# A change to a kernel

A Trainium2 kernel in raw Bass. Each change is traced through the code before it is run; then its result is given, and at the end why.

## The inputs

From the reference program:

~~~python
D_MODEL = 1024
BATCH = 1
SEQ = 512
DEPTH = 2
CHUNK = 64
N_A_LAYERS = DEPTH // 2
N_B_LAYERS = DEPTH - N_A_LAYERS
GMLP_BLOCK = 128
GMLP_WIDTH = D_MODEL
GMLP_GROUPS = 8
GMLP_GROUP_DIM = GMLP_WIDTH // GMLP_GROUPS
ATTN_HEADS = 16
HEAD_DIM = D_MODEL // ATTN_HEADS
LEFT_CHUNKS = 8
BAND_CHUNKS = LEFT_CHUNKS + 1
BAND = BAND_CHUNKS * CHUNK
REL_CLIP = 256
FFN_HIDDEN = 4 * D_MODEL
RMS_EPS = 1e-6
LN_EPS = 1e-5
NEG_INF = -1e30
DEPTH_2 = 1
Q_BLOCK = 128
ROPE_THETA = 10000.0
EPS = 1e-6
GN_EPS = 1e-5
NEG_BIG = -1e30
A_HEADS = 8
A_HEAD_DIM = 64
IDX_HEADS = 8
IDX_DIM = 64
TOPK_MAX = 256
A_WIDTH = A_HEADS * A_HEAD_DIM
R_HEADS = 4
R_QK_DIM = 128
R_V_DIM = 256
R_WIDTH = R_HEADS * R_V_DIM
D_FF = 2816
PLE_DIM = 256
IN_WIDTH = sum(IN_SPLITS)
_drawn_inputs = setup_inputs
def setup_inputs(seed=0):
    out = dict(first_inputs(seed))
    for name, value in second_inputs(seed + 1).items():
        if name != "x":
            out[name + "_2"] = value
    return out
def setup_inputs(seed=0):
    import zlib
    import numpy as np
    out = dict(_drawn_inputs(seed))
    spreads = {}
    factors = {'a_ln_b': 6.324,
     'ffn1_norm_2': 8.0,
     'mix_norm_2': 4.918,
     'ret_gn_2': 8.0,
     'ffn2_norm_2': 8.0,
     'ple_norm_2': 64.0,
     'p_2': 3.166,
     'w_ple_gate_2': 4.689,
     'w_ple_proj_2': 3.167}
    for name, (base, spread) in spreads.items():
        noise = np.random.default_rng([zlib.crc32(name.encode()), seed]).standard_normal(out[name].shape)
        drawn = base * np.exp(spread * noise) if base else spread * noise
        out[name] = __import__('jax').numpy.asarray(drawn.astype(out[name].dtype))
    for name, factor in factors.items():
        out[name] = (out[name] * factor).astype(out[name].dtype)
    return out
~~~

## The kernel

This version passes the check below. Parts that the changes do not touch are left out, as marked.

~~~python
from contextlib import ExitStack, contextmanager
import concourse.bass as bass
from concourse import mybir
F32 = mybir.dt.float32
F32R = mybir.dt.float32r
I32 = mybir.dt.int32
ALU = mybir.AluOpType
ACT = mybir.ActivationFunctionType
AX = mybir.AxisListType.X
P = 128
SEQ = 512
D = 1024
DT = D // P
TT = SEQ // P
SLOTS = 4
UNIT = DT * P
CH = 64
HD = 64
FFN_A = 4096 // P
FFN_B = 2816 // P
NEG = -1e30
TAKEN = -3e38
TWO_PI = 6.283185307179586
TWO_PI_1 = 6.28125
TWO_PI_2 = 507.0 / 2 ** 18
TWO_PI_3 = TWO_PI - TWO_PI_1 - TWO_PI_2
PI_DOWN = 3.1415925
ROUND = 12582912.0
(G_MIX0, G_MIX0_OUT, G_FFN0, G_FFN0_OUT, G_MIX1, G_MIX1_OUT, G_FFN1, G_FFN1_OUT, G_KV,
 G_B_FFN1, G_B_MIX, G_B_FFN2, G_B_PLE, G_B_FINAL, G_RET) = range(15)
C_EPS6, C_EPS5, C_INV64, C_SIGN64, C_INV128, C_SIGN128 = range(6)
def groups_of(tiles):
    return [min(DT, tiles - g) for g in range(0, tiles, DT)]
PRODUCTS = (("gmlp_v", 8), ("gmlp_u", 8), ("gmlp_out", 8), ("ffn_a0", 2 * FFN_A),
            ("att_v", 8), ("att_kq", 16), ("att_out", 8), ("ffn_a1", 2 * FFN_A),
            ("ffn_b1", 2 * FFN_B + 8 * len(groups_of(FFN_B))), ("mix_heads", 11), ("ret_qk", 8), ("ret_v", 8),
            ("ret_gate", 8), ("merge_a", 8), ("merge", 24), ("mix_out", 8), ("ffn_b2", 2 * FFN_B + 8 * len(groups_of(FFN_B))),
            ("ple", 16))
FIRST = {name: sum(n for _, n in PRODUCTS[:k]) for k, (name, _) in enumerate(PRODUCTS)}
UNITS = sum(n for _, n in PRODUCTS)
def weight_plan():
    full = UNIT
    last = groups_of(FFN_B)[-1] * P
    wide_b = 2 * FFN_B + 8 * (len(groups_of(FFN_B)) - 1)
    plan = [((FIRST["ffn_b1"] + wide_b) // 4, [full] * 4), (2, [last] * 4),
            ((FIRST["merge"] - FIRST["mix_heads"]) // 4, [full] * 4), (1, [full] * 3),
            (2, [full, full // 2, full] * 4),
            ((8 + wide_b) // 4, [full] * 4), (2, [last] * 4),
            (4, [full, full // 4] * 2)]
    assert sum(n * len(c) for n, c in plan) == UNITS
# ... lines 51 to 57 stand in the diff
PAIRS = 4
def weight_slot(u):
    for first, end, zero in WIDE:
        if first <= u < end:
            return (u - zero) % (2 * SLOTS)
    out = FIRST["mix_out"]
    if u >= out:
        return u % SLOTS + SLOTS * ((u - out) // SLOTS % 2)
    return u % SLOTS
def slot_before(u):
    return next((v for v in range(u - 1, max(-1, u - 3 * SLOTS), -1) if weight_slot(v) == weight_slot(u)
                 and (weight_slot(u) < SLOTS or u - v == 2 * SLOTS)), None)
def bank_of(u):
    return 7 if u in SPARE else u % SLOTS
class Count:
    def __init__(self, sem, n=0):
        self.sem, self.n, self.terms = sem, n, []
    def now(self, back=0):
        value = self.n - back
        for i, per in self.terms:
            if per:
                value = i * per + value
        return value
    def next(self, k=1):
        self.n += k
        return self.now()
@contextmanager
def loop(eng, times, counts):
    counts = [(c, per) for c, per in counts if per]
    starts = [c.n for c, _ in counts]
    with eng.Fori(0, times) as i:
        for c, per in counts:
            c.terms.append((i, per))
        yield i
    for (c, per), start in zip(counts, starts):
        assert c.n - start == per, (c.sem, c.n - start, per)
        c.terms.pop()
        c.n = start + times * per
def program(nc, xT, weights, gains, cols, lng, lnb, bs, wsT, rel, pos, ident_d, decay, pT, out):
    with ExitStack() as ctx:
        def at(name, kb, shape, dt=F32):
            return nc.alloc_sbuf_tensor_at(name, shape, dt, offset=16512 + int(kb * 1024))
        H = at("H", 0, [P, DT, SEQ])
        M = at("M", 16, [P, DT, SEQ])
        VT = at("VT", 16, [P, TT, D])
        MGL = at("MGL", 80, [P, DT, SEQ], F32R)
        XH = at("XH", 32, [P, DT, SEQ], F32R)
        XL = at("XL", 48, [P, DT, SEQ], F32R)
        ANG = at("ANG", 196, [P, 2, SEQ])
        HH = at("HH", 64, [P, DT, SEQ], F32R)
        HL = at("HL", 80, [P, DT, SEQ], F32R)
        LNG = at("LNG", 64, [P, D])
        LNB = at("LNB", 68, [P, D])
        BS = at("BS", 72, [P, DT, P])
        WST = at("WST", 76, [P, DT, P])
        AQIQ = at("AQIQ", 64, [P, 8, SEQ])
        AK = at("AK", 80, [P, SEQ])
        IK = at("IK", 82, [P, SEQ])
        AVW = at("AVW", 84, [P, TT, P])
        SC = at("SC", 86, [P, 1280])
        MK = at("MK", 91, [P, 1280])
        GT = at("GT", 72, [P, 4, SEQ])
        DECAY = at("DECAY", 188, [P, 4, SEQ])
        YN = at("YN", 196, [P, TT, 256])
        RH = at("RH", 144, [P, DT, SEQ], F32R)
        RL = at("RL", 16, [P, TT, D], F32R)
        GA0 = at("GA0", 72, [P, 4, SEQ])
        GA1 = at("GA1", 176, [P, 4, SEQ])
        MT = at("MT", 188, [P, 4, SEQ])
        RAW = at("RAW", 96, [P, SLOTS, UNIT])
        WH = at("WH", 112, [P, SLOTS, UNIT], F32R)
        WL = at("WL", 128, [P, SLOTS, UNIT], F32R)
# ... lines 130 to 150 left out
        SS = at("SS", 184, [P, SEQ])
        RI = at("RI", 186, [P, SEQ])
        PROB = at("PROB", 188, [P, 2, 2, SEQ])
        PROBT = at("PROBT", 196, [P, 2, SEQ])
        NMX = at("NMX", 203.875, [P, 4])
        SUMX = at("SUMX", 203.90625, [P, 4])
        RECX = at("RECX", 203.9375, [P, 4])
        ROT = at("ROT", 188, [P, 4, SEQ])
        POS = at("POS", 200, [P, SEQ], I32)
        IDENT = at("IDENT", 202, [P, P])
        ONES = at("ONES", 202.5, [P, P])
        GAIN = at("GAIN", 203, [P, 15 * DT])
        COL = at("COL", 203.5, [P, 8])
        RT = at("RT", 203.5625, [P, 8])
        TOP = at("TOP", 203.8125, [P, 8])
        BN = at("BN", 204, [P, TT, 2, 6])
        MV = at("MV", 204.25, [P, TT, 2])
        SD = at("SD", 204.3125, [P, 4])
        RSD = at("RSD", 204.375, [P, 4])
        COS64, SIN64, COS128, SIN128 = (ROT[:, n, :] for n in range(4))
        PS = ctx.enter_context(nc.psum_tensor("PS", [P, 8, SEQ], F32))
        def sem(name):
            return ctx.enter_context(nc.semaphore(name))
        landed = [sem(f"weights_landed{n}") for n in range(SLOTS)]
        high_split = sem("weights_high_split")
        weights_split = sem("weights_split")
        units_done = sem("units_done")
        evacuated = sem("evacuated")
        pool_go, act_go, dve_go = sem("pool_go"), sem("act_go"), sem("dve_go")
        in_const, in_gmlp = sem("in_const"), sem("in_gmlp")
        in_x = [sem(f"in_x{t}") for t in range(DT)]
        in_pos, in_decay, in_p = sem("in_pos"), sem("in_decay"), sem("in_p")
        in_bias = [sem(f"in_bias{a}") for a in range(2)]
        out_written = sem("out_written")
        ones_set = sem("ones_set")
        x_ready = sem("x_parts_ready")
        h_ready = sem("hidden_parts_ready")
        residual = sem("residual_ready")
        sq_ready = sem("squares_ready")
        ss_ready = sem("square_sum_ready")
        xh_ready = sem("high_ready")
        stat_ready = sem("stat_ready")
        root_ready = sem("root_ready")
        ri_ready = sem("rinv_ready")
        spread_ready, ri_copied = sem("rinv_spread"), sem("rinv_copied")
        to_act, act_out = sem("to_act"), sem("act_out")
        dve_self, act_self = sem("dve_self"), sem("act_self")
        v_normed, gate_done, gate_read = sem("v_normed"), sem("gate_done"), sem("gate_read")
        s_done2, x_done, e_done = sem("pair_scores_done"), sem("pair_biased"), sem("pair_exp_done")
        p_done, t_done2, pt_done = sem("pair_probs_ready"), sem("pair_transposed"), sem("pair_probs_t_ready")
        pv_done2, o_high, o_low = sem("pair_values_done"), sem("pair_high_ready"), sem("pair_low_ready")
        avw_done, index_ready = sem("avw_transposed"), sem("index_inputs_ready")
        index_done, relu_done, index_added = sem("index_done"), sem("relu_done"), sem("index_added")
        turned, rotated = sem("rotation_cosine_done"), sem("rotated")
        scores_masked, work_copied = sem("index_scores_masked"), sem("top_work_copied")
        ret_s, ret_p = sem("ret_scores_done"), sem("ret_decayed")
        ret_y, ret_mv, ret_sd = sem("ret_y_done"), sem("ret_variance"), sem("ret_root")
        ret_n, ret_t = sem("ret_normed"), sem("ret_transposed")
        ret_g, ret_c = sem("ret_gate_ready"), sem("ret_gated")
        ret_high, ret_low = sem("ret_high_ready"), sem("ret_low_ready")
        sums_inverted, first_scaled = sem("sparse_sums_inverted"), sem("sparse_first_scaled")
        ya_high, ya_low = sem("sparse_high_ready"), sem("sparse_low_ready")
        ga_ready, gb_ready = sem("merge_gate_a_ready"), sem("merge_gate_b_ready")
        merged, mg_high, mg_low = sem("merged"), sem("merged_high_ready"), sem("merged_low_ready")
        def gain(g, t):
            return GAIN[:, g * DT + t:g * DT + t + 1]
        def col(c):
            return COL[:, c:c + 1]
        def merge_gate(f):
            return GA0[:, f, :] if f < 4 else GA1[:, f - 4, :]
        def swapped(n):
            return T[:, n % 2 * 2 + 1, :] if n < 10 else PS[:, 4 + n % 2, :]
        def ret_bank(c):
            return (7, 1)[c]
        def kq_bank(n):
            return 2 + n % 2 + (4 if n < FIRST["att_kq"] + 2 else 0)
        def n_of(t):
            return P * (t + 1)
        def off(t):
            return P * (t * (t + 1) // 2)
        widths = unit_widths()
        def weights_of(u):
            k = weight_slot(u)
            if k < SLOTS:
                return WH[:, k, :], WL[:, k, :]
            high = WLA[:, k - SLOTS, :] if u < 24 else \
                WHB[:, k - SLOTS, :] if 116 <= u < 120 else WH2[:, k - SLOTS, :]
            low = WLB[:, k - SLOTS, :] if 116 <= u < 120 else WLX[k - SLOTS] if 124 <= u < 128 else                 WL2[:, k - SLOTS, :]
            return high, low
        def pool_splits(u):
            return u >= UNITS or any(first <= u < end for first, end in POOL_RANGES)
        block = ctx.enter_context(nc.Block())
        @block.sync
        def _(sp):
            split = Count(weights_split)
            u = column = 0
            for times, widths in weight_plan():
                per = sum(widths)
                def body(i):
                    c = column
                    for s, w in enumerate(widths):
                        slot = (u + s) % SLOTS
                        sp.wait_ge(weights_split, split.next())
                        src = weights[:, c:c + w] if i is None else weights[:, bass.ds(i * per + c, w)]
                        sp.dma_start(RAW[:, slot, 0:w], src).then_inc(landed[slot], 16)
                        c += w
                if times == 1:
                    body(None)
                else:
                    with loop(sp, times, [(split, len(widths))]) as i:
                        body(i)
                u += times * len(widths)
                column += times * per
            sp.wait_ge(out_written, 16 * DT)
        @block.gpsimd
        def _(pool):
            pool.sem_inc(weights_split, SLOTS)
            nc.gpsimd.memset(ONES[:], 1.0).then_inc(ones_set, 1)
            pool.wait_ge(ones_set, 1)
            def split_units(u, n, step=0):
                for v in range(u, u + n):
                    w = widths[v]
                    raw = RAW[:, v % SLOTS, 0:w]
                    high, low = weights_of(v)
                    pool.wait_ge(landed[v % SLOTS], 16 * (v // SLOTS + 1) + step * 16)
                    if v == FIRST["att_out"] + SLOTS:
                        pool.wait_ge(units_done, FIRST["att_out"] + SLOTS)
                    elif slot_before(v) is not None:
                        pool.wait_ge(units_done, slot_before(v) + 1 + SLOTS + step * SLOTS)
                    nc.gpsimd.tensor_tensor(high[:, 0:w], raw, ONES[:, 0:1].to_broadcast([P, w]),
                                            ALU.mult).then_inc(high_split, 1)
                    pool.wait_ge(high_split, v + 1 + step * SLOTS)
                    nc.gpsimd.tensor_tensor(low[:, 0:w], raw, high[:, 0:w].bitcast(F32),
                                            ALU.subtract).then_inc(weights_split, 1)
            for first, end in POOL_RANGES:
                if first:
                    pool.wait_ge(weights_split, SLOTS + first)
                u = first
                while u < end:
                    same = 1
                    while u + same * SLOTS + SLOTS <= end and \
                            widths[u + same * SLOTS:][:SLOTS] == widths[u:u + SLOTS] and \
                            all(weight_slot(u + v) == v % SLOTS == (u + v) % SLOTS and
                                slot_before(u + v) == u + v - SLOTS for v in range((same + 1) * SLOTS)):
                        same += 1
                    if same > 1:
                        with pool.Fori(0, same) as i:
                            split_units(u, SLOTS, i)
# ... lines 299 to 304 left out
        def _(pe):
            pe.sem_inc(units_done, SLOTS)
# ... lines 307 to 310 left out
            def product(tiles, xh, xl, ready=None, after=None):
# ... lines 312 to 317 left out
                for k in range(tiles):
                    if ready is not None:
# ... lines 320 to 322 left out
                    if k == tiles - 1:
                        last.then_inc(units_done, 1)
# ... lines 325 to 331 left out
            def together(*units, before_last=None, high=None):
                first = split.n - SLOTS
                deepest = max(tiles for tiles, *_ in units)
                for k in range(deepest):
                    if k == deepest - 1 and before_last:
                        before_last()
                    if high:
# ... lines 339 to 348 left out
                        for s, (tiles, xh, xl, ready) in enumerate(units):
                            last = nc.tensor.matmul(PS[:, (first + s) % SLOTS, :], weights_of(first + s)[0][:, w],
                                                    xl[:, k, :], start=False, stop=(k == tiles - 1))
                            if k == tiles - 1:
                                last.then_inc(units_done, 1)
                        continue
                    for s, (tiles, xh, xl, ready) in enumerate(units):
# ... lines 356 to 361 left out
                        if all(ready is not before for *_, before in units[:s]):
# ... lines 363 to 365 left out
                        if kk == tiles - 1:
                            last.then_inc(units_done, 1)
            def products(xh, xl, ready=None, before_last=None):
                if ready is not None:
# ... lines 370 to 376 left out
            def half_by_banks():
                first = split.n
                for q in range(4):
# ... lines 380 to 383 left out
                    for j in range(TT):
# ... lines 385 to 387 left out
                        for kk in range(2):
                            k = 2 * q + kk
                            w = slice(kk * SEQ, kk * SEQ + SEQ)
                            for x, wt in (XH, high), (XH, low), (XL, high):
                                last = nc.tensor.matmul(PS[:, (first + j) % SLOTS, :], x[:, k, tok], wt[:, w],
                                                        start=(k == 0 and x is XH and wt is high),
                                                        stop=(k == DT - 1 and x is XL))
                    last.then_inc(units_done, 1)
            def token_major_half(ready=None, before_last=None, high_now=None):
                first = split.n
                for q in range(4):
# ... lines 399 to 402 left out
                    for kk in range(2):
# ... lines 404 to 409 left out
                        for passes in ((XH, high), (XH, low)), ((XL, high),):
                            if ready is not None and passes[0][0] is XL:
                                pe.wait_ge(ready.sem, ready.now(back=DT - 1 - k))
                            for j in range(TT):
                                tok = slice(j * P, j * P + P)
                                for x, wt in passes:
                                    last = nc.tensor.matmul(PS[:, (first + j) % SLOTS, :], x[:, k, tok], wt[:, w],
                                                            start=(k == 0 and x is XH and wt is high),
                                                            stop=(k == DT - 1 and x is XL))
                    last.then_inc(units_done, 1)
            def products_token_major(ready=None, before_last=None, high_now=None):
                if ready is not None:
# ... lines 422 to 491 left out
            kq0 = FIRST["att_kq"]
            out0 = FIRST["att_out"]
            def kq_tile(j):
                n, k = kq0 + j // DT, j % DT
                xh, xl = (XH, XL) if n % 2 == 0 else (HH, HL)
                if k == 0:
                    pe.wait_ge(weights_split, n + 1 + SLOTS)
                    if n >= kq0 + 2:
                        pe.wait_ge(evacuated, n + 3)
                last = three_passes(kq_bank(n), n, slice(k * P, k * P + P), xh, xl, k, k == DT - 1)
                if k == DT - 1:
                    last.then_inc(units_done, 1)
# ... lines 504 to 514 left out
            def out_tile(j):
                n, k = (out0 + j % 2, j // 2) if j < 2 * DT - 2 else (out0 + 2, j - 2 * DT + 2)
                if k == 0:
                    pe.wait_ge(weights_split, n + 1 + SLOTS)
                    pe.wait_ge(evacuated, n + 1 if n != out0 + 1 else out0 + SLOTS)
                    if n == out0 + 2:
# ... lines 521 to 524 left out
            def filler(j):
                if j < 2 * DT * DT:
                    kq_tile(j)
                elif j < 2 * DT * DT + 3 * (DT - 1):
                    out_tile(j - 2 * DT * DT)
            def pair_scores(s):
                p, t = divmod(s, TT)
                if t == 0:
                    pe.wait_ge(evacuated, kq0 + 2 * p + 2 + SLOTS)
# ... lines 534 to 577 left out
            for n in range(out0, out0 + 3):
                out_high(n, DT - 1)
            pe.wait_ge(o_low, DT)
            for n in range(out0, out0 + 3):
                out_low(n, DT - 1).then_inc(units_done, 1)
            split.n, bank.n = out0 + 3 + SLOTS, out0 + 3
            for n in range(out0 + 3, out0 + DT):
# ... lines 585 to 589 left out
                last.then_inc(units_done, 1)
# ... lines 591 to 634 left out
            def two_bank_tile(u, k, evacuations):
# ... lines 636 to 639 left out
                if k == DT - 1:
                    last.then_inc(units_done, 1)
# ... lines 642 to 734 left out
            def branch_b_product():
# ... lines 736 to 745 left out
                last.then_inc(units_done, 1)
# ... lines 747 to 768 left out
        def _(act):
# ... lines 770 to 783 left out
            def split_high(u, turn=0):
                if pool_splits(u):
                    return
                if pool_splits(u - 1):
                    act.wait_ge(high_split, u)
                slot, w = u % SLOTS, widths[u]
                act.wait_ge(landed[slot], turn * 16 + 16 * (u // SLOTS + 1))
                S.activation(weights_of(u)[0][:, 0:w], RAW[:, slot, 0:w], ACT.Copy).then_inc(high_split, 1)
# ... lines 792 to 796 left out
            def pre_norm(gs, free, ready, evacuates=None):
                act.wait_ge(units_done, free + SLOTS)
                for t in range(DT):
# ... lines 800 to 804 left out
                    if evacuates is not None:
                        split_high(evacuates + t + AHEAD)
            def branch_squares(first, m=M):
                ev.n = SLOTS + first
                for t in range(DT):
                    act.wait_ge(evacuated, ev.next())
                    square(m[:, t, :])
                    split_high(first + t + AHEAD)
# ... lines 813 to 825 left out
            def ffn(first, tiles, gated, tables=False):
# ... lines 827 to 829 left out
                def plain_units(u, n, turn):
                    for s in range(n):
# ... lines 832 to 835 left out
                        S.activation(HH[:, s, :], T[:, 1, :], ACT.Copy).then_inc(act_out, 1)
                        split_high(u + s + AHEAD, turn)
                def gated_units(u, n, turn):
                    for s in range(n):
                        act.wait_ge(evacuated, ev.next())
                        S.activation(T[:, 1, :], T[:, 0, :], ACT.Silu).then_inc(act_out, 1)
                        split_high(u + 2 * s + AHEAD, turn)
                        ev.next()
                        act.wait_ge(to_act, ta.next())
                        passed()
                        S.activation(HH[:, s, :], T[:, 2, :], ACT.Copy).then_inc(act_out, 1)
                        split_high(u + 2 * s + 1 + AHEAD, turn)
                def down_units(u, turn, tables=False):
                    for s in range(DT):
                        act.wait_ge(evacuated, ev.next())
                        if tables and s < 4:
                            act.wait_ge(to_act, ta.next())
                            S.activation(ROT[:, (1, 0, 3, 2)[s], :], ANG[:, 0, :], ACT.Sin).then_inc(act_out, 1)
                        split_high(u + s + AHEAD, turn)
                up = gated_units if gated else plain_units
                per = DT * ups + DT
                up(first, DT, 0)
                down_units(first + DT * ups, 0, tables)
                with loop(act, len(sizes) - 2, [(ev, per), (ta, DT if gated else 0),
                                                (me, 0 if gated else DT)]) as o:
                    up(first + per, DT, o * (per // SLOTS))
                    down_units(first + per + DT * ups, o * (per // SLOTS))
                up(first + per * (len(sizes) - 1), sizes[-1], 0)
            act.wait_ge(in_const, 48)
            for t in range(DT):
                act.wait_ge(in_x[t], 16)
                S.activation(XH[:, t, :], H[:, t, :], ACT.Copy, scale=gain(G_MIX0, t)).then_inc(xh_ready, 1)
                square(H[:, t, :])
            norm_rows()
            for j in range(2 * TT):
                act.wait_ge(evacuated, ev.next())
                S.activation(VT[:, j % TT, j // TT * SEQ:j // TT * SEQ + SEQ], T[:, j % 4, :],
                             ACT.Gelu_apprx_tanh).then_inc(act_out, 1)
            act.wait_ge(to_act, ta.next())
            S.activation(SD[:], MV[:, :, 1], ACT.Sqrt, bias=col(C_EPS5)).then_inc(act_out, 1)
            for f in range(DT):
                act.wait_ge(evacuated, ev.next())
                S.activation(R1[:, f, :], T[:, f % 4, :], ACT.Gelu_apprx_tanh).then_inc(act_out, 1)
            for g in range(DT):
                act.wait_ge(to_act, ta.next())
                S.activation(XH[:, g, :], T[:, g % 2, :], ACT.Copy).then_inc(xh_ready, 1)
            branch_squares(FIRST["gmlp_out"])
            branch_root()
            pre_norm([(G_FFN0, XH)], FIRST["ffn_a0"], hn)
            norm_rows()
            ffn(FIRST["ffn_a0"], FFN_A, False)
            branch_squares(FIRST["att_v"] - DT)
            branch_root()
            pre_norm([(G_KV, XH)], FIRST["att_v"], hn)
            norm_rows()
            act.wait_ge(units_done, FIRST["att_v"] + SLOTS + SLOTS)
            for t in range(DT):
                S.activation(HH[:, t, :], H[:, t, :], ACT.Copy, scale=gain(G_MIX1, t)).then_inc(xh_ready, 1)
                if t % 2 == 1:
                    split_high(FIRST["att_v"] + DT + t // 2)
            def load_bias(p):
                h = slice(2 * p, 2 * p + 2)
                to = slice(p % 2 * 2, p % 2 * 2 + 2)
                act.dma_start(BIAS[CH:P, to, :], rel[CH:P, h, :]).then_inc(in_bias[p % 2], 16)
                act.dma_start(BIAS[0:CH, to, 0:SEQ - CH], rel[0:CH, h, 0:SEQ - CH]).then_inc(in_bias[p % 2], 16)
            def high_output(p):
                act.wait_ge(pv_done2, 2 * TT * (p + 1))
                S.activation(OH[:, p, :], PS[:, p % 2, :], ACT.Copy).then_inc(o_high, 1)
            def probs_out(s):
                n = n_of(s % TT)
                for hh in range(2):
                    act.wait_ge(t_done2, 2 * s + hh + 1)
# ... lines 908 to 913 stand in the diff
            for s in range(DT * TT):
                p, t = divmod(s, TT)
                if t == 1 and p:
                    high_output(p - 1)
                if s:
                    probs_out(s - 1)
                for hh in range(2):
                    c = s % 2 * 2 + hh
                    act.wait_ge(x_done, 2 * s + hh + 1)
                    x = PROB[:, s % 2, hh, 0:n_of(t)]
                    S.activation(x, x, ACT.Exp, bias=NMX[:, c:c + 1], scale=-1.0,
# ... lines 925 to 932 stand in the diff
            norm_rows()
            ffn(FIRST["ffn_a1"], FFN_A, False)
            act.dma_start(POS[:], pos).then_inc(in_pos, 16)
            branch_squares(FIRST["ffn_b1"] - DT)
            branch_root()
            pre_norm([(G_B_FFN1, XH)], FIRST["ffn_b1"], hn)
            norm_rows()
            ffn(FIRST["ffn_b1"], FFN_B, True, tables=True)
            pre_norm([(G_B_MIX, XH)], FIRST["mix_heads"] - DT, hn, FIRST["mix_heads"] - DT)
            norm_rows()
            def swap_halves(n, u, half):
                act.wait_ge(turned, n + 1)
                if n >= 2:
                    act.wait_ge(rotated, n - 1)
                src = PS[:, u % SLOTS, :]
                for b in range(0, P, half):
                    o = b + half if b // half % 2 == 0 else b - half
                    last = S.activation(swapped(n)[o:o + half, :], src[b:b + half, :], ACT.Copy)
                last.then_inc(act_out, 1)
            heads = FIRST["mix_heads"]
            for n in range(5):
                swap_halves(n, heads + n, 32)
            def relus(first, last):
                for n in range(first, last):
                    t = n // 8
                    act.wait_ge(index_done, n + 1)
                    if n >= 4:
                        act.wait_ge(index_added, n - 3)
                    S.activation(RELU[:, n % 4, 0:n_of(t)], PS[:, 4 + n % 4, 0:n_of(t)], ACT.Relu)\
                     .then_inc(relu_done, 1)
            relus(0, 10)
            for t in range(TT):
                swap_halves(5 + t, heads + 6 + t, 32)
                act.wait_ge(scores_masked, t + 1)
                if t:
                    c = slice(off(t), off(t) + n_of(t))
                    S.activation(MK[:, c], SC[:, c], ACT.Copy).then_inc(work_copied, 1)
                relus(8 * t + 10, min(8 * t + 18, 32))
            swap_halves(9, heads + 10, 32)
            for n in range(8):
                swap_halves(10 + n, FIRST["ret_qk"] + n, 64)
            act.wait_ge(rotated, 18)
            act.dma_start(DECAY[:], decay).then_inc(in_decay, 16)
            rg0, ga0 = FIRST["ret_gate"], FIRST["merge_a"]
            def ret_silu(n):
                act.wait_ge(evacuated, rg0 + n + 1 + SLOTS)
                S.activation(GT[:, n % 4, :], GT[:, n % 4, :], ACT.Silu).then_inc(ret_g, 1)
            for h in range(4):
                ret_silu(2 * h)
                act.wait_ge(ret_mv, h + 1)
                S.activation(SD[:], MV[:, :, 1], ACT.Sqrt, bias=col(C_EPS5)).then_inc(ret_sd, 1)
                ret_silu(2 * h + 1)
                for c in range(2):
                    f = 2 * h + c
                    act.wait_ge(ret_c, f + 1)
                    S.activation(RH[:, f, :], PS[:, ret_bank(c), :], ACT.Copy, scale=gain(G_RET, f))\
                     .then_inc(ret_high, 1)
            first_step, last_step = DT * TT, DT * TT + PAIRS * TT
            def sparse_high(p):
                act.wait_ge(pv_done2, 2 * (first_step + TT * (p + 1)))
                S.activation(YAH[:, p, :], PS[:, p % 2, :], ACT.Copy).then_inc(ya_high, 1)
            def sparse_probs_out(s):
                n = n_of((s - first_step) % TT)
                for hh in range(2):
                    act.wait_ge(t_done2, 2 * s + hh + 1)
                    act.wait_ge(pv_done2, 2 * s - 1 + hh)
                    S.activation(PROBT[:, hh, 0:n], PS[:, 6 + hh, 0:n], ACT.Copy).then_inc(pt_done, 1)
            def split_behind(m):
                act.wait_ge(evacuated, ga0 + m + 1 + SLOTS)
                split_high(ga0 + m + SLOTS)
            for s in range(first_step, last_step):
                p, t = divmod(s - first_step, TT)
# ... lines 1005 to 1024 left out
            for f in range(DT):
# ... lines 1026 to 1029 left out
                split_high(u + SLOTS)
                act.wait_ge(evacuated, ev.next())
                split_high(u + 1 + SLOTS)
                act.wait_ge(evacuated, ev.next())
                split_high(u + 2 + SLOTS)
                act.wait_ge(merged, f + 1)
                S.activation(MGH[:, f, :], MT[:, 3, :], ACT.Copy).then_inc(mg_high, 1)
            act.wait_ge(units_done, FIRST["mix_out"] + SLOTS)
            for u in range(FIRST["mix_out"] + SLOTS, FIRST["mix_out"] + 2 * SLOTS):
                split_high(u)
# ... lines 1040 to 1049 left out
            for t in range(DT):
                act.wait_ge(evacuated, ev.next())
                S.activation(T[:, 3, :], T[:, 2, :], ACT.Sigmoid).then_inc(act_out, 1)
                split_high(FIRST["ple"] + 2 * t + AHEAD)
# ... lines 1054 to 1056 left out
                split_high(FIRST["ple"] + 2 * t + 1 + AHEAD)
# ... lines 1058 to 1063 left out
        def _(dve):
            dve.sem_inc(evacuated, SLOTS)
            V = nc.vector
            done = Count(units_done, SLOTS)
# ... lines 1068 to 1076 left out
            def unit(shift=0):
                bank = bank_of(done.n - SLOTS + shift)
                dve.wait_ge(units_done, done.next())
                return PS[:, bank, :]
            def split_low(u, turn=0):
                if pool_splits(u):
                    return
                if pool_splits(u - 1):
                    dve.wait_ge(weights_split, SLOTS + u)
                slot, w = u % SLOTS, widths[u]
                dve.wait_ge(high_split, turn * SLOTS + u + 1)
                high, low = weights_of(u)
                V.tensor_tensor(low[:, 0:w], RAW[:, slot, 0:w], high[:, 0:w].bitcast(F32),
                                ALU.subtract).then_inc(weights_split, 1)
# ... lines 1091 to 1138 left out
            def branch(u, added, m=M, shift=0):
                for t in range(DT):
# ... lines 1141 to 1146 left out
                    split_low(u + t + AHEAD)
            def ffn(first, tiles, gated, tail, tables=False):
# ... lines 1149 to 1154 left out
                def plain_units(u, n, turn):
                    for s in range(n):
# ... lines 1157 to 1160 left out
                        split_low(u + s + AHEAD, turn)
                def gated_units(u, n, turn):
                    for s in range(n):
                        src = unit()
                        V.tensor_tensor(T[:, 0, :], src, RI[:], ALU.mult).then_inc(evacuated, 1)
                        split_low(u + 2 * s + AHEAD, turn)
# ... lines 1167 to 1172 left out
                        split_low(u + 2 * s + 1 + AHEAD, turn)
                def down_units(u, turn, added, tables=False):
                    for s in range(DT):
# ... lines 1176 to 1182 left out
                        split_low(u + s + AHEAD, turn)
# ... lines 1184 to 1217 left out
            def half_step(u, gs):
                for t in range(DT + 1):
# ... lines 1220 to 1229 left out
                    if t:
                        square_and_rest(t - 1, gs)
                        split_low(u + t - 1 + AHEAD)
# ... lines 1233 to 1236 left out
            for half in range(2):
                first = done.n
                dve.wait_ge(units_done, done.next(4))
# ... lines 1240 to 1267 left out
                    dve.wait_ge(gate_done, g + 1)
                    dve.wait_ge(to_act, 1 + g)
                    V.tensor_tensor(T[:, 2, :].rearrange("p (n i) -> p n i", i=P),
                                    PS[:, 4 + g % 4, :].rearrange("p (n i) -> p n i", i=P),
                                    BS[:, g:g + 1, :].to_broadcast([P, TT, P]), ALU.add).then_inc(gate_read, 1)
                    dve.wait_ge(gate_read, g + 1)
                    V.tensor_tensor(T[:, g % 2, :], T[:, 2, :], R1[:, g, :], ALU.mult).then_inc(to_act, 1)
                if g:
                    dve.wait_ge(xh_ready, xh.next())
                    V.tensor_tensor(XL[:, g - 1, :], T[:, (g - 1) % 2, :], XH[:, g - 1, :].bitcast(F32),
                                    ALU.subtract).then_inc(x_ready, 1)
            branch(FIRST["gmlp_out"], False)
            branch_rinv()
            post_and_pre(G_MIX0_OUT, x_parts(G_FFN0))
            rinv()
            ffn(FIRST["ffn_a0"], FFN_A, False, lambda u: branch(u, True))
            branch_rinv()
            post_and_pre(G_FFN0_OUT, x_parts(G_KV))
            recip()
            sp_.next()
            def token_major(half, to):
                first = done.n
                dve.wait_ge(units_done, done.next(4))
                for j in range(TT):
                    V.tensor_scalar(VT[:, j, half * SEQ:half * SEQ + SEQ], PS[:, (first + j) % SLOTS, :],
                                    RT[:, 4 + j:5 + j], None, ALU.mult).then_inc(evacuated, 1)
            token_major(0, VT)
            dve.wait_ge(ri_copied, rc.next())
            for t in range(DT):
                low_part(t, G_MIX1, HH, HL, h_ready)
                if t % 2 == 1:
                    split_low(FIRST["att_v"] + DT + t // 2)
            token_major(1, VT)
            link(V.memset(BIAS[0:CH, :, SEQ - CH:SEQ], NEG))
            kq0, out0 = FIRST["att_kq"], FIRST["att_out"]
            def take_k(p):
                dve.wait_ge(units_done, done.next())
                V.tensor_tensor(KQ[:, p % 2, :], PS[:, kq_bank(kq0 + 2 * p), :], RI[:], ALU.mult).then_inc(evacuated, 1)
            def take_q(p):
                dve.wait_ge(units_done, done.next())
                V.scalar_tensor_tensor(KQ[:, 2 + p % 2, :], PS[:, kq_bank(kq0 + 2 * p + 1), :], HD ** -0.5, RI[:], ALU.mult, ALU.mult)\
                 .then_inc(evacuated, 1)
            def low_output(p):
                dve.wait_ge(o_high, p + 1)
                t = slice(p * P, p * P + P)
                V.tensor_tensor(OL[:, :, t], PS[:, p % 2, :].rearrange("p (t n) -> p t n", t=TT),
                                OH[:, p, :].rearrange("p (t n) -> p t n", t=TT).bitcast(F32), ALU.subtract)\
                 .then_inc(o_low, 1)
            take_k(0)
            take_q(0)
            for s in range(DT * TT):
                p, t = divmod(s, TT)
                n = n_of(t)
                if t == 0:
                    dve.wait_ge(in_bias[p % 2], 32 * (p // 2 + 1))
                for hh in range(2):
                    c = s % 2 * 2 + hh
                    dve.wait_ge(s_done2, 2 * s + hh + 1)
                    if s >= 2:
                        dve.wait_ge(t_done2, 2 * s - 3 + hh)
                    V.tensor_tensor_reduce(PROB[:, s % 2, hh, 0:n], PS[:, 4 + hh, 0:n],
                                           BIAS[:, p % 2 * 2 + hh, SEQ - n:SEQ],
                                           -1.0, 3e38, ALU.add, ALU.min, NMX[:, c:c + 1]).then_inc(x_done, 1)
                if t == 1 and p < DT - 1:
                    take_k(p + 1)
                if t == 3 and p < DT - 1:
                    take_q(p + 1)
                if t == 1 and p:
                    low_output(p - 1)
                for hh in range(2):
                    c = s % 2 * 2 + hh
                    x = PROB[:, s % 2, hh, 0:n]
# ... lines 1340 to 1346 stand in the diff
            rinv()
            ffn(FIRST["ffn_a1"], FFN_A, False, lambda u: branch(u, True))
            branch_rinv()
            post_and_pre(G_FFN1_OUT, x_parts(G_B_FFN1))
            rinv()
            ffn(FIRST["ffn_b1"], FFN_B, True, lambda u: half_step(u, x_parts(G_B_MIX)), tables=True)
            recip()
            sp_.next()
            dve.wait_ge(ri_copied, rc.next())
            for n in range(4):
                V.tensor_tensor(ROT[:, n, :], ROT[:, n, :], PS[:, 5, :], ALU.mult).then_inc(dve_self, 1)
            dve.wait_ge(dve_self, me.next(4))
            def cosine_part(n, cos, scale):
                if n >= 2:
                    dve.wait_ge(rotated, n - 1)
                V.scalar_tensor_tensor(T[:, n % 2 * 2, :], unit(), scale, cos, ALU.mult, ALU.mult).then_inc(turned, 1)
            def sine_part(n, dst, sin, scale):
                dve.wait_ge(act_out, ao.next())
                V.scalar_tensor_tensor(swapped(n), swapped(n), scale, sin, ALU.mult, ALU.mult).then_inc(evacuated, 1)
                dve.wait_ge(evacuated, FIRST["mix_heads"] + n + 1 + (n > 4) + SLOTS)
                V.tensor_tensor(dst, swapped(n), T[:, n % 2 * 2, :], ALU.add).then_inc(rotated, 1)
            cosine_part(0, COS64, HD ** -0.5)
            for n in range(4):
                cosine_part(n + 1, COS64, HD ** -0.5 if n < 3 else 1.0)
                sine_part(n, AQIQ[:, 4 + n, :], SIN64, HD ** -0.5)
            sine_part(4, IK[:], SIN64, 1.0)
            dve.wait_ge(rotated, 4)
            V.tensor_tensor(T[:, 2, :], unit(), RI[:], ALU.mult).then_inc(evacuated, 1)
            dve.wait_ge(avw_done, 1)
            link(V.tensor_copy(AVW[:].rearrange("p t n -> p (t n)"), PS[:, 7, :]))
            V.tensor_scalar(AVW[:, :, HD:HD + 8], AVW[:, :, HD:HD + 8], 8 ** -0.5, None, ALU.mult)\
             .then_inc(index_ready, 1)
            dve.wait_ge(index_ready, 1)
            def index_adds(t, first, last):
                s = SC[:, off(t):off(t) + n_of(t)]
                for h in range(first, last):
                    n = 8 * t + h
                    w = AVW[:, t, HD + h:HD + h + 1]
                    dve.wait_ge(relu_done, n + 1)
                    if h == 0:
                        V.tensor_scalar(s, RELU[:, n % 4, 0:n_of(t)], w, None, ALU.mult).then_inc(index_added, 1)
                    else:
                        dve.wait_ge(index_added, n)
                        V.scalar_tensor_tensor(s, RELU[:, n % 4, 0:n_of(t)], w, s, ALU.mult, ALU.add)\
                         .then_inc(index_added, 1)
                if last == 8:
                    dve.wait_ge(index_added, 8 * t + 8)
                    V.memset(s[0:CH, n_of(t) - CH:n_of(t)], NEG).then_inc(scores_masked, 1)
            index_adds(0, 0, 8)
            for t in range(TT):
                cosine_part(5 + t, COS64, HD ** -0.5)
                if t < TT - 1:
                    index_adds(t + 1, 0, 2)
                sine_part(5 + t, AQIQ[:, t, :], SIN64, HD ** -0.5)
                if t < TT - 1:
                    index_adds(t + 1, 2, 8)
            cosine_part(9, COS64, 1.0)
            sine_part(9, AK[:], SIN64, 1.0)
            def take(first, rounds):
                for r in range(first, first + rounds):
                    t = 1 + r // 16
                    if r % 16 == 0:
                        dve.wait_ge(work_copied, t)
                    work = MK[:, off(t):off(t) + n_of(t)]
                    link(V.max(TOP[:], work))
                    link(V.match_replace(work, TOP[:], work, TAKEN))
            for n in range(8):
                scale = 1.0 if n % 2 == 0 else P ** -0.5
                cosine_part(10 + n, COS128, scale)
                take(3 * n, 2)
                sine_part(10 + n, R1[:, n, :], SIN128, scale)
# ... lines 1418 to 1438 left out
            def two_bank_unit(u, dst):
                dve.wait_ge(units_done, done.next())
# ... lines 1441 to 1488 left out
            for s in range(first_step, last_step):
# ... lines 1490 to 1509 left out
                if t % 2 == 1 and s > first_step + 2:
                    split_low(ga0 + (s - first_step - 3) // 2 + SLOTS)
            two_bank_unit(ga0 + DT - 1, merge_gate(DT - 1))
            sparse_low(PAIRS - 1)
            split_low(ga0 + DT - 1 + SLOTS)
            for f in range(DT):
                u = FIRST["merge"] + 3 * f
                V.tensor_tensor(MT[:, 0, :], unit(), RI[:], ALU.mult).then_inc(evacuated, 1)
                split_low(u + SLOTS)
# ... lines 1519 to 1521 left out
                split_low(u + 1 + SLOTS)
# ... lines 1523 to 1527 left out
                split_low(u + 2 + SLOTS)
# ... lines 1529 to 1531 left out
            for u in range(FIRST["mix_out"] + SLOTS, FIRST["mix_out"] + 2 * SLOTS):
                split_low(u)
            for t in range(DT + 1):
                if t < DT:
                    V.tensor_tensor(H[:, t, :], unit(), H[:, t, :], ALU.add).then_inc(evacuated, 1)
                if t:
                    pre_tile(t - 1, x_parts(G_B_FFN2))
                    split_low(FIRST["mix_out"] + t - 1 + AHEAD)
# ... lines 1540 to 1546 left out
            for t in range(DT):
# ... lines 1548 to 1553 left out
                split_low(FIRST["ple"] + 2 * t + AHEAD)
                add_square(t == 0)
                split_low(FIRST["ple"] + 2 * t + 1 + AHEAD)
# ... lines 1557 to 1673 left out
~~~

## The check

Each version is built for the chip and then run in the instruction-level simulator with its race detector on. The run must end, and the outputs must be finite and agree with the reference within bounds. A version can fail by a data race, a semaphore race, a deadlock, NaN or inf, wrong values, a read of memory that it has not written, or a refusal by the build. The simulator fills memory that was never written with NaN and refuses most reads of bytes that still belong to an earlier tile.

## Change 1, to the kernel above

~~~diff
--- before.py
+++ after.py
@@ -51,7 +51,7 @@
     return plan
 def unit_widths():
     return [w for times, widths in weight_plan() for _ in range(times) for w in widths]
-POOL_RANGES = ((0, 28), (100, 124), (256, 295))
+POOL_RANGES = ((0, 28), (256, 295))
 AHEAD = 8
 WIDE = ((20, 96, 16), (116, 256, 112))
 SPARE = (28, 124, 188, 331)
@@ -908,6 +908,14 @@
                     if s:
                         act.wait_ge(pv_done2, 2 * s - 1 + hh)
                     S.activation(PROBT[:, hh, 0:n], PS[:, 6 + hh, 0:n], ACT.Copy).then_inc(pt_done, 1)
+            def split_ahead(s):
+                if s % 2 == 0:
+                    v = FIRST["att_kq"] + SLOTS + s // 2
+                    act.wait_ge(units_done, v - SLOTS + 1 + SLOTS)
+                    split_high(v)
+                elif s > 28:
+                    act.wait_ge(units_done, FIRST["att_out"] + SLOTS)
+                    split_high(FIRST["att_out"] + SLOTS + (s - 29) // 2)
             act.wait_ge(units_done, FIRST["att_kq"] + SLOTS)
             load_bias(0)
             load_bias(1)
@@ -925,8 +933,11 @@
                                  accum_out=SUMX[:, c:c + 1]).then_inc(e_done, 1)
                 if t == TT - 1 and p + 2 < DT:
                     load_bias(p + 2)
+                split_ahead(s)
             probs_out(DT * TT - 1)
             high_output(DT - 1)
+            for v in (6, 7):
+                split_high(FIRST["att_out"] + v)
             branch_squares(FIRST["att_out"], m=M2)
             branch_root()
             pre_norm([(G_FFN1, XH)], FIRST["ffn_a1"], hn)
@@ -1340,7 +1351,13 @@
                     dve.wait_ge(e_done, 2 * s + hh + 1)
                     link(V.reciprocal(RECX[:, c:c + 1], SUMX[:, c:c + 1]))
                     V.tensor_scalar(x, x, RECX[:, c:c + 1], None, ALU.mult).then_inc(p_done, 1)
+                if s % 2 == 0:
+                    split_low(kq0 + SLOTS + s // 2)
+                elif s > 28:
+                    split_low(out0 + SLOTS + (s - 29) // 2)
             low_output(DT - 1)
+            for v in (6, 7):
+                split_low(out0 + v)
             branch(FIRST["att_out"], False, m=M2, shift=2)
             branch_rinv()
             post_and_pre(G_MIX1_OUT, x_parts(G_FFN1), m=M2)
~~~

### Trace

**Step 1. The diff, hunk by hunk.**
- Hunk 1: `POOL_RANGES` loses `(100, 124)`. `pool_splits(u)` becomes false for 100..123, so the Pool engine no longer writes their high and low parts or increments `high_split` and `weights_split` for them.
- Hunk 2: a new ACT helper `split_ahead(s)` waits on `units_done` and calls `split_high`, which reads RAW, writes the high buffer and increments `high_split`.
- Hunk 3: `split_ahead(s)` ends each ACT attention step. After the loop, `split_high(FIRST["att_out"] + v)` runs for v = 6, 7.
- Hunk 4: DVE calls `split_low` at the end of each even attention step and of the odd ones above 28, and again for v = 6, 7. These calls wait on `high_split`, write the low buffer and increment `weights_split`.

No tensor, bank or semaphore is added.

**Step 2. Unit numbers.** Summing `PRODUCTS`: gmlp takes 0..23 and `ffn_a0` 24..87. `att_v` is 88..95, `att_kq` 96..111, `att_out` 112..119, and `ffn_a1` starts at 120. So kq0 = 96 and out0 = 112. The loops run `for s in range(DT * TT)`, s = 0..31.

**Step 3. Hunk 1: does every unit in 100..123 get exactly one split?** Before the loop, ACT and DVE split `FIRST["att_v"] + DT + t // 2` for odd t, which is 96..99. In the loop, even s gives 100 + s//2: s = 0 is 100, s = 16 is 108, s = 30 is 115. Odd s above 28 gives s = 29 → 116 and s = 31 → 117. The tail gives 118 and 119.

`branch_squares(FIRST["att_out"], m=M2)` calls `split_high(112 + t + 8)`, which is 120..127, and `branch(FIRST["att_out"], ...)` calls `split_low` on the same units. Units 120..123 used to return early there and now run. Coverage is complete, with no unit done twice.

**Step 4. Pool hand-over.** Pool's next range starts at 256 behind `pool.wait_ge(weights_split, SLOTS + first)` = 260. It cannot increment either semaphore for units near 100. In `split_high(100)`, `pool_splits(99)` is false, so there is no additional wait. From unit 28 up to unit 255, ACT alone increments `high_split`.

**Step 5. Is the high buffer free when ACT writes it?** The line is `act.wait_ge(units_done, v - SLOTS + 1 + SLOTS)`. For v = 100 it waits for 101; with the initial 4 that means units 0..96 are done, and slot 0's earlier user is 96. For v = 108 it waits for 109, so unit 104 is done. For v = 114 it waits for 115, so unit 110 is done. DVE needs unit 110 in `take_k(7)` at s = 25, before s = 28. For v = 116 the wait is `FIRST["att_out"] + SLOTS` = 116, so units 0..111 are done. Unit 111 is needed by `take_q(7)` at s = 27. These waits can be met if the omitted filler placement in PE matches those takes, and the overwrite suspicion closes on that line.

**Step 6. Has RAW landed?** The sync engine issues unit u after `weights_split` reaches u + 1. With the initial 4, that is after u − 3 low splits, so units through u − 4 are split. For unit 116 the value is 117, met once 0..112 are split. Unit 112 is split at s = 24, so `landed[0]` can reach 16 * 30 for unit 116. RAW slot 0 is therefore no obstacle at s = 29. Unit 115 in slot 3 needs 111 split, which happens at s = 22.

**Step 7. The order of the splits against the counter.** `split_low(u)` identifies its unit only by count: `dve.wait_ge(high_split, turn * SLOTS + u + 1)`. Is the ACT issue order ascending? The trips are:
- s = 0: unit 100, `high_split` goes 100 → 101; DVE waits for 101. Met.
- s = 2: unit 101, value 102; DVE waits for 102. Met.
- s = 16: unit 108, value 109; DVE waits for 109. Met.
- s = 28: unit 114, value 115; DVE waits for 115. Met.
- s = 29: unit 116, value 116; DVE waits for 116 + 1 = 117. Not met by this increment.
- s = 30: unit 115 would bring the value to 117.

The even branch still has unit 115 left when the odd branch starts on 116. The order is 114, 116, 115, 117.

**Step 8. Can ACT supply the missing increment while DVE waits at s = 29?** ACT reaches `split_ahead(30)` only after its step-30 Exp work, which begins with `act.wait_ge(x_done, 2 * s + hh + 1)`, that is 61 for hh = 0. DVE increments `x_done` in the `V.tensor_tensor_reduce` of step 30, the 61st increment. That instruction follows the step-29 `split_low(116)` in DVE's program. At that wait DVE has issued 2 * 30 = 60 such increments, for s = 0..29.

So DVE waits for `high_split` ≥ 117 while ACT waits for `x_done` ≥ 61. The only remaining sources are each other's later instructions. The Trainium skill describes each engine as its own instruction stream, synchronized with the others only through semaphores, and the VectorE queue as strict FIFO. DVE's step-30 reduce therefore cannot pass the waiting subtract.

**Step 9. Could another increment break the cycle?** Pool is held at 260 on `weights_split` (step 4). PE and sync never increment `high_split`. No printed `x_done` increment comes from another engine. PE can finish its own pending work but produces neither value. The cycle closes on every schedule.

**Step 10. Remaining places.** Units 117, 118 and 119 come after the cycle. On their own they would be counted correctly: after both 116 and 115 the value is 117, and unit 117 brings it to 118. The high writes are ordinary ACT copies from SBUF, and the low parts are ordinary DVE subtracts; both forms already exist in the helpers and their operands are all in SBUF. `weights_of(116)` gives WHB and WLB slot 0; their byte placement is in omitted lines, so an overlap with live attention buffers cannot be decided. PE's filler schedule is also omitted; an earlier stall there would still be the same kind of failure.

**Step 11. Weighing.** Coverage, slot reuse and RAW arrival close. The inverted order of 115 and 116 does not: at s = 29 DVE needs 117 where ACT has given 116, and ACT's next increment lies behind DVE's step 30. This is certain on every schedule, while an overlap under WHB or WLB is only undecided. The run is forecast to stop with ACT and DVE waiting on each other in the last attention pair.

Verdict before the run: it deadlocks (chance of passing: 3 in 100).

### Result

The version deadlocked.

~~~text
DeadlockException: Deadlock detected!
simulate(): machine quiescent with 18 timeline(s) still parked — deadlock:
  Core 0: DVE waits for PL, PL waits for DVE.
  The program has branches, so an instruction said to be still to come may never run.
  Core 0: DVE is stuck at I-15726 (TensorTensor, kernel.py:1100): weights_high_split (Sem104) is 116 and must be >= 117. PL I-596 (TensorTensor, kernel.py:280) would add 1, but comes 1 instruction after I-595, where PL is stuck; 250 more instructions would add to it.
  Core 0: PL is stuck at I-595 (EventSemaphore, just before kernel.py:280): weights_split (Sem105) is 119 and must be >= 260. DVE I-15726 (TensorTensor, kernel.py:1100) would add 1, but DVE is stuck at it; 251 more instructions would add to it.
  Core 0: SP is stuck at I-18482 (FusedRegOps, just before kernel.py:255): 
~~~

## Trying a fix

Steps 7 and 8: `weights_high_split` at 116 is 115 units plus unit 116's early split; DVE wants 117. `weights_split` at 119 is 4 + 115. PL's 260 is a bystander; ACT falls in the cut part. Odd step 29 must not precede unit 115.

~~~diff
--- before.py
+++ after.py
@@ -914,7 +914,7 @@
                     act.wait_ge(units_done, v - SLOTS + 1 + SLOTS)
                     split_high(v)
-                elif s > 28:
+                elif s > 30:
                     act.wait_ge(units_done, FIRST["att_out"] + SLOTS)
-                    split_high(FIRST["att_out"] + SLOTS + (s - 29) // 2)
+                    split_high(FIRST["att_out"] + SLOTS)
             act.wait_ge(units_done, FIRST["att_kq"] + SLOTS)
             load_bias(0)
@@ -937,5 +937,5 @@
             probs_out(DT * TT - 1)
             high_output(DT - 1)
-            for v in (6, 7):
+            for v in (5, 6, 7):
                 split_high(FIRST["att_out"] + v)
             branch_squares(FIRST["att_out"], m=M2)
@@ -1354,8 +1354,8 @@
                 if s % 2 == 0:
                     split_low(kq0 + SLOTS + s // 2)
-                elif s > 28:
-                    split_low(out0 + SLOTS + (s - 29) // 2)
+                elif s > 30:
+                    split_low(out0 + SLOTS)
             low_output(DT - 1)
-            for v in (6, 7):
+            for v in (5, 6, 7):
                 split_low(out0 + v)
             branch(FIRST["att_out"], False, m=M2, shift=2)
~~~

Both engines now split 114 at s = 28, 115 at s = 30, 116 at s = 31 and 117 to 119 in the tail, so each count names its unit. Unit 117 comes later, but it lands once 113 is split, and the PE loop over `out0 + 3` onward follows the attention steps. The placement of WHB and WLB and the filler schedule are left out; Pool wrote the same buffers behind the same count of 116, so the remaining risk is small. Chance of passing: 88 in 100.

The patched version passed the check.

The pass confirms that unit 115 before 116 removes the deadlock; the patched version was not run on a chip. The patch cures the fault. `high_split` and `weights_split` now rise in unit order, and no wait is added. Unit 116 is split at s = 31 and unit 117 only after the loop. ACT and DVE still split all of 100 to 123, and no further place needs mending.

## Why change 1 failed

`split_low(u)` waits for a count, `high_split` at least u + 1, which matches the increment of unit u, for every u, only if the high parts are made in ascending order without a gap. Before the change `POOL_RANGES` held `(100, 124)`, and one Pool loop, `for v in range(u, u + n)`, made both parts of each unit in order. That ACT is parked at its step-30 wait on `x_done` is likely, as its wait is not printed.

A chip would hang too: by the code neither wait can be met, and the Trainium skill's hang guide lists unsatisfiable semaphore waits as a cause.

The trace in hindsight. The forecast was right. Steps 7 and 8 decided it, and both hold. The message settles that ACT got past its freeing and landing waits for unit 116, since 116 increments need that high part, so steps 5 and 6 held up to there, and that the left-out PE filler did not stall earlier. Step 5 depended on that filler, and step 9's claim about PE rests partly on left-out lines. The failing run does not settle the WHB and WLB placement of step 10; the patched version still splits unit 116 in the attention loop, at s = 31, and passed the simulator.

To carry over. When split work is moved between engines and its consumer waits for unit number plus one on a shared counter, list the units step by step across every branch and check that they ascend without a gap. Where they do not, check that each wait still covers its unit and that no increment it needs lies behind the waiting consumer.
